# Multi-layer transformer forward pass with several attention and gated feed-forward blocks

A Trainium2 kernel in Tile, and a series of changes to it. Each change is traced through the code, then its result is given.

Most weights arrive by DMA as chunks of up to four slabs listed in `plan`; each chunk is split into a rounded part `wh` on the scalar engine and a remainder `wl` on the vector engine, with three slots for each. Matmuls form the products with these chunks from `wh`, `wl` and the split activations `hi` and `lo`, and accumulate in PSUM banks. `take` hands out the split chunks in order, and `ahead` keeps the splitting in front of the matmuls by comparing a count of split slabs with `goal`. Attention and other side work are generators on `side`, advanced one step per `tick`, and short deferred steps wait in `later`. Tile's tracking of tile accesses orders the engines, and the closing loop holds each engine to trace order.

## The inputs

The reference program's inputs, by name, type and shape:

~~~text
x: float32 [1, 256, 1024]
mem: float32 [1, 256, 1024]
mix_norm_g: float32 [1, 1024]
w_in: float32 [1, 1024, 3072]
moba_out_g: float32 [1, 512]
diff_lambda: float32 [1, 4, 64]
diff_subln_g: float32 [1, 128]
w_out: float32 [1, 1024, 1024]
rel_bias_table: float32 [32, 12]
cross_norm_g: float32 [1, 1024]
mem_norm_g: float32 [1, 1024]
w_cq: float32 [1, 1024, 1024]
w_ck: float32 [1, 1024, 1024]
w_cv: float32 [1, 1024, 1024]
w_co: float32 [1, 1024, 1024]
ffn_norm_g: float32 [1, 1024]
w_gate: float32 [1, 1024, 2816]
w_up: float32 [1, 1024, 2816]
w_down: float32 [1, 2816, 1024]
final_norm_g: float32 [1024]
p_2: float32 [2, 1, 256, 256]
positions_2: int32 [1, 256]
mix_norm_2: float32 [2, 1024]
ffn_norm_2: float32 [2, 1024]
ffn_w_up_2: float32 [2, 1024, 5632]
ffn_conv_w_2: float32 [2, 3, 5632]
ffn_conv_b_2: float32 [2, 5632]
ffn_w_down_2: float32 [2, 2816, 1024]
ple_norm_2: float32 [2, 1024]
ple_w_gate_2: float32 [2, 1024, 1024]
ple_w_proj_2: float32 [2, 256, 1024]
hy_w_in_2: float32 [1, 1024, 2304]
hy_q_norm_2: float32 [1, 64]
hy_k_norm_2: float32 [1, 64]
hy_sinks_2: float32 [1, 8]
hy_conv_w_2: float32 [1, 3, 512]
hy_w_out_2: float32 [1, 1024, 1024]
gla_w_in_2: float32 [1, 1024, 3088]
gla_w_gate_up_2: float32 [1, 16, 512]
gla_gate_bias_2: float32 [1, 512]
gla_o_norm_2: float32 [1, 256]
gla_w_out_2: float32 [1, 1024, 1024]
~~~

## The kernel

This version passes the check below. Parts that the changes do not touch are left out, as marked.

~~~python
import math
from contextlib import ExitStack
import numpy as np
import concourse.bass as bass
import concourse.tile as tile
from concourse import mybir
from concourse._compat import with_exitstack
F32 = mybir.dt.float32
F32R = mybir.dt.float32r
I32 = mybir.dt.int32
AF = mybir.ActivationFunctionType
ALU = mybir.AluOpType
AX = mybir.AxisListType
PSUM = bass.MemoryType.PSUM
DRAM = bass.MemoryType.DRAM
P = 128
D = 1024
S = 256
DFF = 2816
EPS = 1e-6
NEG = -1e30
LAMBDA_INIT = 0.8 - 0.6 * math.exp(-0.3 * 0)
MAGIC = 12582912.0
C1 = 6.28125
C2 = float(np.float32(2 * math.pi - C1))
C3 = float(np.float32(2 * math.pi - C1 - C2))
LEVELS = (64, 32, 16, 8, 4, 2, 1)
def _constants():
    t = np.arange(P)
    ident = np.eye(P, dtype=np.float32)
    tri = (t[None, :] >= t[:, None]).astype(np.float32) / 16.0
    win = np.where(np.concatenate([t[None, :] > t[:, None], t[None, :] <= t[:, None]], 1), 0.0, NEG).astype(np.float32)
    lvl = np.zeros((P, len(LEVELS), 64), np.int32)
    for i, w in enumerate(LEVELS):
        s, u = t[:, None], t[t % (2 * w) >= w][None, :]
        lvl[:, i] = (s // (2 * w) == u // (2 * w)) & (s % (2 * w) < w)
    dist = 255 - np.arange(384)
    n = np.maximum(dist, 0)
# ... lines 39 to 41 left out
    for u in range(384):
        onehot[32 if dist[u] < 0 else bucket[u], u] = 1.0
    freq = (np.float32(10000.0) ** (-np.arange(0, 64, 2, dtype=np.float32) / np.float32(64))).astype(np.float32)
    return {
# ... lines 46 to 48 left out
def body(ctx: ExitStack, tc: tile.TileContext, a, out):
    nc = tc.nc
    const = ctx.enter_context(tc.tile_pool(name="const", bufs=1))
    wp = ctx.enter_context(tc.tile_pool(name="wp", bufs=3))
    s4 = ctx.enter_context(tc.tile_pool(name="s4", bufs=22))
    t2 = ctx.enter_context(tc.tile_pool(name="t2", bufs=10))
    sm = ctx.enter_context(tc.tile_pool(name="sm", bufs=3))
    ps = ctx.enter_context(tc.tile_pool(name="ps", bufs=4, space=PSUM))
    pa = ctx.enter_context(tc.tile_pool(name="pa", bufs=3, space=PSUM))
    po = ctx.enter_context(tc.tile_pool(name="po", bufs=1, space=PSUM))
    dr = ctx.enter_context(tc.tile_pool(name="dr", bufs=1, space=DRAM))
    uid = [0]
    def nm(p):
        uid[0] += 1
        return f"{p}{uid[0]}"
    def T4(dt=F32):
        return s4.tile([P, 1024], dt, tag="s4", name=nm("a"))
    def T4k(dt=F32):
        return T4(dt).rearrange("p (k t) -> p k t", k=4)
    def T2(dt=F32):
        return t2.tile([P, 512], dt, tag="t2", name=nm("t"))
    def SM(n, tag):
        return sm.tile([P, n], F32, tag=tag, name=nm(tag))
    def BM():
        return ps.tile([P, 512], F32, tag="mm", name=nm("mm"))
    def BA():
        return pa.tile([P, 512], F32, tag="at", name=nm("at"))
    def BO():
        return po.tile([P, 512], F32, tag="ob", name=nm("ob"))
    def bc(ap, shape):
        return ap.to_broadcast(shape)
    small = nc.gpsimd.dma_start
    ident = const.tile([P, P], F32, name="ident")
    nc.sync.dma_start(ident, a["c_ident"])
    def vec(ap):
        return ap.rearrange("(k p) -> k p", p=P)
    def row_bcast(ap, n):
        return ap.rearrange("(o n) -> o n", o=1).to_broadcast([P, n])
    def columns(dst, aps, dma=small):
        raw, o = const.tile([P, P], F32, tag="rows", bufs=4, name=nm("rows")), 0
        for ap in aps:
            dma(raw[o:o + ap.shape[0], :], ap)
            o += ap.shape[0]
        def finish():
            b = BA()
            nc.tensor.transpose(b[:, :o], raw[:o, :], ident[:o, :o])
            nc.vector.tensor_copy(dst, b[:, :o])
        return finish
    gain = {}
    def gains(items, dma=small):
        tl = const.tile([P, sum(ap.shape[0] for _, ap in items)], F32, name=nm("gain"))
        o = 0
        for n, ap in items:
            gain[n] = tl[:, o:o + ap.shape[0]]
            o += ap.shape[0]
        return columns(tl, [ap for _, ap in items], dma)
    ones = const.tile([P, P], F32, name="ones")
    nc.gpsimd.memset(ones, 1.0)
    warm = const.tile([P, 1], F32, name="warm")
    def table(func):
        nc.scalar.activation(warm, ones[:, :1], func)
    table(AF.Sqrt)
    XT = const.tile([P, 8, S], F32, name="XT")
    xin = a["x"][0].rearrange("(t p) d -> p t d", p=P)
    xtok = [T4().rearrange("p (t d) -> p t d", t=2) for _ in range(2)]
    nc.sync.dma_start(xtok[0], xin[:, :, :512])
    gains([("mix", vec(a["mix_norm_g"][0]))], nc.sync.dma_start)()
    tri = const.tile([P, P], F32, name="tri")
    win = const.tile([P, S], F32, name="win")
    lvl = const.tile([P, len(LEVELS), 64], I32, name="lvl")
    gmoba = const.tile([P, 512], F32, name="gmoba")
    ggla = const.tile([P, 256], F32, name="ggla")
    gq = const.tile([P, 64], F32, name="gq")
    gk = const.tile([P, 64], F32, name="gk")
    FC = const.tile([P, 2, 4, 44], F32, name="FC")
    plan = []
    def plan_F(groups, k0s=(0, 4), nk=8):
        for k0 in k0s:
            for cols in groups:
                segs, o = [], 0
                for src, c0, wd in cols:
                    segs.append((src, k0, c0, wd, o))
                    o += wd
                plan.append((segs, min(4, nk - k0), o))
    def plan_T(src, c0, W, nk=8):
        plan_F([[(src, c0, W)]], range(0, nk, 4), nk)
    def plan_all():
        def one(src, c0):
            plan_F([[(src, c0, 512)]])
        def both(src, order=(0, 4)):
            plan_F([[(src, 0, 512)], [(src, 512, 512)]], order)
        def ffn(up, gate0, down):
            for j in range(0, DFF, 256):
                plan_F([[(gate0[0], gate0[1] + j, 256), (up[0], up[1] + j, 256)]])
            for half in range(2):
                plan_F([[(down, half * 512, 512)]], range(0, 22, 4), 22)
# ... lines 145 to 160 left out
        for i in range(2):
# ... lines 162 to 169 left out
            ffn((wu, DFF), (wu, 0), a["ffn_w_down_2"][i])
            for c0, W in ((0, 512), (512, 256), (768, 256)) if i else ((0, 512), (512, 512)):
                plan_T(a["ple_w_gate_2"][i], c0, W)
    plan_all()
    raws, parts = {}, {}
    loads, copies, splits = [0], [0, 0], [0, 0]
    def load(part=None):
        c = loads[0]
        if c == len(plan):
            return
        segs, nk, W = plan[c]
        if part in (None, 0):
            raws[c] = wp.tile([P, 4, 512], F32, tag="wr", name=nm("wr"))
        if part in (None, 3):
            loads[0] += 1
        for src, k0, c0, wd, o in segs:
            if part is not None:
                c0, wd, o = c0 + part * P, P, part * P
            nc.sync.dma_start(
                raws[c][:, :nk, o:o + wd],
                src[k0 * P:(k0 + nk) * P, c0:c0 + wd].rearrange("(k p) c -> p k c", p=P),
            )
    def split_first(f):
        if f == 0:
            parts[0] = tuple(wp.tile([P, 4, 512], F32R, tag=g, name=nm(g)) for g in ("wh", "wl"))
        split(*(z[:, :, f * P:(f + 1) * P] for z in (raws[0], *parts[0])))
        if f == 3:
            copies[0] = splits[0] = 1
            load()
    def step(at):
        c, k = at
        at[:] = [c, k + 2] if k + 2 < plan[c][1] else [c + 1, 0]
        return c, slice(k, k + 2), plan[c][2]
    def copy_next():
        if copies[0] < len(plan):
            c, ks, W = step(copies)
            if ks.start == 0:
                parts[c] = tuple(wp.tile([P, 4, 512], F32R, tag=g, name=nm(g)) for g in ("wh", "wl"))
            nc.scalar.copy(parts[c][0][:, ks, :W], raws[c][:, ks, :W])
    def split_next():
        if copies == splits:
            copy_next()
        c, ks, W = step(splits)
        wh, wl = parts[c]
        nc.vector.tensor_sub(wl[:, ks, :W], raws[c][:, ks, :W], wh[:, ks, :W])
        if splits[1] == 0:
            load()
    use = [0]
    def take():
        use[0] += 1
        return parts[use[0] - 1]
    lag = [0.0]
    def ease(n):
        lag[0] = min(lag[0] + n, 5)
    def ahead(q):
        i = use[0] - 1
        if i == 0:
            return
        cum = [sum(x[1] for x in plan[:c]) for c in (i + 2, i + 3)]
        goal = cum[0] + (q + 1) * (cum[1] - cum[0]) // 4 - max(4 - i, 0) - int(lag[0])
        lag[0] = max(lag[0] - 0.34, 0)
        while splits[0] < len(plan) and sum(x[1] for x in plan[:splits[0]]) + splits[1] + 1 < goal:
            split_next()
            if copies == splits and splits[1]:
                copy_next()
    def split(src, hi, lo):
        nc.scalar.copy(hi, src)
        nc.vector.tensor_sub(lo, src, hi)
    later = []
    def after(n, f):
        later.append([n, f])
    def quarter():
        for x in list(later):
            x[0] -= 1
            if x[0] <= 0:
                later.remove(x)
                x[1]()
    def flush():
        while later:
            quarter()
    side = []
    def tick():
        while side:
            try:
                next(side[0])
                return
            except StopIteration:
                side.pop(0)
    def drain():
        while side:
            tick()
    def group_F(h, groups=1, k0s=(0, 4), nk=8, done=None, late=0):
        banks = [[BM() for _ in range(2)] for _ in range(groups)]
        n, tot = [[0, 0] for _ in range(groups)], nk * 6
        for k0 in k0s:
            if groups > 1 and k0 != k0s[0]:
                drain()
            kn = min(4, nk - k0)
            for g in range(groups):
                wh, wl = take()
                for f in range(4):
                    ahead(f)
                    b = f // 2
                    dst = banks[g][b][:, (f % 2) * S:(f % 2) * S + S]
                    for k in range(kn):
                        hi, lo = h[k0 + k]
                        for w, x in ((wh, hi), (wh, lo), (wl, hi)):
                            nc.tensor.matmul(dst, w[:, k, f * P:(f + 1) * P], x, start=n[g][b] == 0, stop=n[g][b] == tot - 1)
# ... lines 278 to 305 left out
    def new_h():
        hs = []
        for _ in range(2):
            hi, lo = T4k(F32R), T4k(F32R)
            hs += [(hi[:, k, :], lo[:, k, :]) for k in range(4)]
        return hs
    def transposes(src, kp):
        b = v3(BA(), 2)
        for j in range(2):
            for t in range(2):
                nc.tensor.transpose(b[:, j, t * P:(t + 1) * P], src[:, t, (kp * 2 + j) * P:(kp * 2 + j + 1) * P], ident)
        return b
    def trans_in(src, h, half, kp, gn):
        b, k0 = transposes(src, kp), half * 4 + kp * 2
        for j in range(2):
            nc.scalar.activation(h[k0 + j][0], b[:, j, :], AF.Copy, scale=gn[:, k0 + j:k0 + j + 1])
        for j in range(2):
            nc.vector.scalar_tensor_tensor(h[k0 + j][1], b[:, j, :], gn[:, k0 + j:k0 + j + 1], h[k0 + j][0], ALU.mult, ALU.subtract)
    def sumsq(src, ss, half):
        for t in range(2):
            junk = T2()
            nc.scalar.activation(junk, src[:, t, :], AF.Square, accum_out=ss[:, half * 2 + t:half * 2 + t + 1])
    def rsqrt_mean(ss, n, width, tag=None, r=None):
        v, q = SM(n, "v"), SM(n, "q")
        r = SM(n, tag) if r is None else r
        nc.vector.tensor_scalar(v, ss, 1.0 / width, EPS, ALU.mult, ALU.add)
        nc.scalar.activation(q, v, AF.Sqrt)
        nc.vector.reciprocal(r, q)
        nc.vector.tensor_mul(q, r, r)
        nc.vector.tensor_mul(q, q, v)
        nc.vector.tensor_scalar(q, q, -0.5, 1.5, ALU.mult, ALU.add)
        nc.vector.tensor_mul(r, r, q)
        return r
    def rstd_of(ss, tag):
        s = SM(2, "ssum")
        nc.vector.tensor_add(s, ss[:, 0:2], ss[:, 2:4])
        return rsqrt_mean(s, 2, D, tag)
    def row_tile(tag="rbc"):
        return sm.tile([P, S], F32, tag=tag, bufs=2, name=nm(tag))
    def row_scale(r, rb):
        b = BA()
        for t in range(2):
            dg = T2()
            nc.vector.tensor_scalar(dg[:, :P], ident, r[:, t:t + 1], None, ALU.mult)
            nc.tensor.matmul(b[:, t * P:(t + 1) * P], ones, dg[:, :P], start=True, stop=True)
        nc.vector.tensor_copy(rb, b[:, :S])
# ... lines 352 to 367 left out
        def total():
            b = BA()
            for t in range(2):
                for i, z in enumerate((acc[:, :S], end[0][:, :S], end[0][:, S:])):
                    nc.tensor.matmul(b[:, t:t + 1], z[:, t * P:(t + 1) * P], ones[:, :1], start=i == 0, stop=i == 2)
            return b[:, :2]
        return square, total
    def add_in(i, bank):
        xs = XT[:, 2 * i:2 * i + 2, :].rearrange("p k t -> p (k t)")
        nc.vector.tensor_add(xs, bank, xs)
    def split_x(h, i, g):
        for k in (2 * i, 2 * i + 1):
            hi, lo = h[k]
            nc.scalar.activation(hi, XT[:, k, :], AF.Copy, scale=g[:, k:k + 1])
            nc.vector.scalar_tensor_tensor(lo, XT[:, k, :], g[:, k:k + 1], hi, ALU.mult, ALU.subtract)
    def residual(h, nk, then, order=(0, 4)):
        def done(i, bank):
            ease(1 if nk == 8 else 2)
            add_in(i, bank)
            then(i)
            if i == 1:
                table(AF.Sqrt)
# ... lines 390 to 394 left out
    def norm_hook(g):
        h = new_h()
        square, total = squares()
        def hook(i):
            split_x(h, i, g)
            square(i)
        return h, total, hook
    def norm_rest(total, rows=True, at=(4, 7)):
        rs, rbc = SM(2, "rs"), row_tile() if rows else None
        after(at[0], lambda: rsqrt_mean(total(), 2, D, r=rs))
        if rows:
            after(at[1], lambda: row_scale(rs, rbc))
        return rs, rbc
    def v3(b, n):
        return b.rearrange("p (j t) -> p j t", j=n)
    def rb2(rb, n=2):
        return rb.unsqueeze(1).to_broadcast([P, n, S])
    h, ss = new_h(), SM(4, "ss")
    load(0)
    load(1)
    nc.sync.dma_start(xtok[1], xin[:, :, 512:])
    load(2)
    load(3)
    load()
    load()
    tab = const.tile([64, 12], F32, name="tab")
    nc.gpsimd.memset(tab[32:33], NEG)
    oneh, lamr = T2(), T2()
    small(tab[:32], a["rel_bias_table"])
    small(oneh[:33, :384], a["c_onehot"])
    small(lamr[:, :256], row_bcast(a["diff_lambda"][0].rearrange("a b -> (a b)"), 256))
    rs, rbc = SM(2, "rs"), row_tile()
    def x_in(i):
        nc.vector.tensor_copy(XT[:, 2 * i:2 * i + 2, :], transposes(xtok[i // 2], i % 2))
    x_in(0)
    x_in(1)
    split_first(0)
    split_x(h, 0, gain["mix"])
    split_x(h, 1, gain["mix"])
    def start():
        split_first(1)
        yield
        split_first(2)
        x_in(2)
        sumsq(xtok[0], ss, 0)
        split_x(h, 2, gain["mix"])
        yield
        split_first(3)
        x_in(3)
        split_x(h, 3, gain["mix"])
        yield
        split_next()
        sumsq(xtok[1], ss, 1)
        split_next()
        yield
        s = SM(2, "ssum")
        nc.vector.tensor_add(s, ss[:, 0:2], ss[:, 2:4])
        rsqrt_mean(s, 2, D, r=rs)
        yield
        yield
        row_scale(rs, rbc)
        yield
        bias_rows()
        yield
        more_gains()
        yield
        lambdas()
    side.append(start())
    bias = []
    def bias_rows():
        rb_ps = BA()
        nc.tensor.matmul(rb_ps[:12, :384], tab[:33, :], oneh[:33, :384], start=True, stop=True)
        rrow = T2()
        nc.vector.tensor_scalar(rrow[:12, :384], rb_ps[:12, :384], 8.0, None, ALU.mult)
        for g in range(3):
            skew = dr.tile([4, P, 384], F32, name=nm("skew"))
            small(skew, rrow[4 * g:4 * g + 4, :384].unsqueeze(1).to_broadcast([4, P, 384]))
            bias.append(T4k())
            small(bias[g], bass.AP(skew.tensor, skew.offset + 127, [[383, P], [P * 384, 4], [1, S]]))
    small(gmoba, row_bcast(a["moba_out_g"][0], 512))
    more_gains = gains([("sub", vec(a["diff_subln_g"][0])), ("mem", vec(a["mem_norm_g"][0])), ("cross", vec(a["cross_norm_g"][0])), ("ffn", vec(a["ffn_norm_g"][0])),
           ("fin", vec(a["final_norm_g"]))]
          + [(f"{k}{i}", vec(a[f"{k}_norm_2"][i])) for i in range(2) for k in ("mix", "ffn", "ple")]
          + [("hyc", a["hy_conv_w_2"][0].rearrange("t (k p) -> (t k) p", p=P))])
    def scaled(dst, bank, rb, n, scale=None):
        if scale is None:
            nc.vector.tensor_mul(dst, v3(bank, n), rb2(rb, n))
        else:
            nc.vector.scalar_tensor_tensor(dst, v3(bank, n), scale, rb2(rb, n), ALU.mult, ALU.mult)
    def proj_F(h, rb, scale=None, late=0):
        o = T4k()
        group_F(h, done=lambda b, bank: scaled(o[:, 2 * b:2 * b + 2, :], bank, rb, 2, scale), late=late)
        return o
    def proj_T(h, W, r):
        banks = group_T(h, W)
        o = T4()[:, :2 * W].rearrange("p (t w) -> p t w", t=2)
        for t in range(2):
            nc.scalar.activation(o[:, t, :], banks[t][:, :W], AF.Copy, scale=r[:, t:t + 1])
        return o
    def half_rows(tl, hd):
        return tl[(hd % 2) * 64:(hd % 2) * 64 + 64, hd // 2, :]
    def scores(t, heads, qf, kf, bf, init, nmx, sums):
        n = S if t else P
        per = 512 // n
        heads = sorted(heads, key=lambda x: x % 2)
        outs = {}
        for h0 in range(0, len(heads), per):
            hs = heads[h0:h0 + per]
            b = BA()
            for j, hd in enumerate(hs):
                nc.tensor.matmul(b[:, j * n:(j + 1) * n], qf(hd)[:, t * P:(t + 1) * P], kf(hd)[:, :n],
                                 start=True, stop=True)
            lg = T2()
            for j, hd in enumerate(hs):
                nc.vector.tensor_tensor_reduce(
                    lg[:, j * n:(j + 1) * n], b[:, j * n:(j + 1) * n], bf(hd)[:, S - n:], -0.125,
                    init(hd), ALU.add, ALU.min, nmx[:, hd:hd + 1])
            for j, hd in enumerate(hs):
                nc.scalar.activation(lg[:, j * n:(j + 1) * n], lg[:, j * n:(j + 1) * n], AF.Exp, scale=-1.0,
                                     bias=nmx[:, hd:hd + 1], accum_out=sums[:, hd:hd + 1])
                outs[hd] = lg[:, j * n:(j + 1) * n]
        return outs
# ... lines 517 to 542 left out
    def attend(score, mid, vf, dv, post, dst, g=None):
        def pv(ob, pts):
            for hd, blocks in pts.items():
                for s, pt in enumerate(blocks):
                    nc.tensor.matmul(ob[:, hd * dv:(hd + 1) * dv], pt, vf(hd, s), start=s == 0, stop=s == len(blocks) - 1)
        st = [(SM(8, "nmx"), SM(8, "sums"), SM(8, "rc")) for _ in range(2)]
        lo, hi, al = range(4), range(4, 8), range(8)
        e0 = score(1, lo, st[1])
        yield
        yield
        e1 = score(1, hi, st[1])
        yield
        m0 = mid(1, lo, e0, st[1])
        yield
        p0 = probs_T(1, m0)
        yield
        m1 = mid(1, hi, e1, st[1])
        yield
        p1 = probs_T(1, m1)
        yield
        e2 = score(0, al, st[0])
        yield
        ob = BO()
        pv(ob, p0)
        yield
        m2 = mid(0, al, e2, st[0])
        pv(ob, p1)
        yield
        o1 = post(1, st[1], ob)
        yield
        p2 = probs_T(0, m2)
        yield
        yield
        trans_out(o1, dst, 1, g)
        ob = BO()
        pv(ob, p2)
        yield
        o0 = post(0, st[0], ob)
        yield
        yield
        yield
        trans_out(o0, dst, 0, g)
# ... lines 585 to 593 left out
    nlam = const.tile([P, 1], F32, name="nlam")
    def lambdas():
        lv = lamr[:, :256].rearrange("p (a b c) -> p a b c", a=2, b=2)
        lp = lamr[:, 256:384].rearrange("p (a c) -> p a c", a=2)
        nc.vector.tensor_mul(lp, lv[:, :, 0, :], lv[:, :, 1, :])
        lsum = SM(2, "lsum")
        nc.vector.tensor_reduce(lsum, lp, AX.X, ALU.add)
        nc.scalar.activation(lsum, lsum, AF.Exp)
        nc.vector.scalar_tensor_tensor(nlam, lsum[:, 1:2], -LAMBDA_INIT, lsum[:, 0:1], ALU.add, ALU.subtract)
# ... lines 603 to 617 left out
    side.append(attend(
        lambda t, hs, st: scores(t, hs, lambda x: half_rows(qa, x), lambda x: half_rows(ka, x),
                                 lambda x: bias[x // 4][:, x % 4, :], lambda x: 3e38, st[0], st[1]),
        lambda t, hs, e, st: {x: e[x] for x in hs},
        lambda x, s: va[:, s, x * 64:(x + 1) * 64], 64, moba_post, mixA))
    memt = [T4().rearrange("p (t d) -> p t d", t=2) for _ in range(2)]
    for half in range(2):
        small(memt[half], a["mem"][0].rearrange("(t p) d -> p t d", p=P)[:, :, half * 512:(half + 1) * 512])
    qb = proj_F(h, rbc)
    kb = proj_F(h, rbc)
    hm, ssm, rsm, rbm = new_h(), SM(4, "ssm"), SM(2, "rsm"), row_tile("rbm")
    def memory():
        for half in range(2):
            for kp in range(2):
                trans_in(memt[half], hm, half, kp, gain["mem"])
                yield
            sumsq(memt[half], ssm, half)
# ... lines 635 to 639 left out
        row_scale(rsm, rbm)
    side.append(memory())
    vb = proj_T(h, 512, rs)
    drain()
    mixB = (T4k(F32R), T4k(F32R))
    def diff_mid(t, hs, e, st):
        nmx, sums, rc = st
        a0, n = hs[0], len(hs)
        nc.vector.reciprocal(rc[:, a0:a0 + n], sums[:, a0:a0 + n])
        pd = {}
        for hd in range(a0 // 2, (a0 + n) // 2):
            m0, m1 = 2 * hd, 2 * hd + 1
            nc.vector.tensor_scalar(e[m1], e[m1], rc[:, m1:m1 + 1], nlam, ALU.mult, ALU.mult)
            nc.vector.scalar_tensor_tensor(e[m0], e[m0], rc[:, m0:m0 + 1], e[m1], ALU.mult, ALU.add)
            pd[hd] = e[m0]
        return pd
    def diff_post(t, st, ob):
        o3 = v3(ob, 4)
        r4 = head_norm(o3, 4, P, 1.0 - LAMBDA_INIT, "r4")
        o = T2()
        nc.vector.tensor_mul(v3(o, 4), o3, bc(r4.unsqueeze(2), [P, 4, P]))
        return o
    side.append(attend(
        lambda t, hs, st: scores(t, hs, lambda x: half_rows(qb, x), lambda x: half_rows(kb, x),
                                 lambda x: bias[2][:, x // 2, :], lambda x: 3e38, st[0], st[1]),
        diff_mid, lambda x, s: vb[:, s, x * P:(x + 1) * P], P, diff_post, mixB, gain["sub"]))
    KT = [proj_F(hm, rbm, late=0 if c else 2) for c in range(2)]
    V = [proj_T(hm, 512, rsm) for _ in range(2)]
    drain()
    mix = [(tl[0][:, k, :], tl[1][:, k, :]) for tl in (mixA, mixB) for k in range(4)]
    h, total, hook = norm_hook(gain["cross"])
    residual(mix, 8, hook)
    rs, rbc = norm_rest(total)
    oc = [(T4k(F32R), T4k(F32R)) for _ in range(2)]
    def cross(c, q):
        nmx, sums, rc = SM(4, "cn"), SM(4, "cs"), SM(4, "cr")
        def score(hd):
            sb = v3(BA(), 2)
            for t in range(2):
                for k in range(2):
                    nc.tensor.matmul(sb[:, t, :], q[:, 2 * hd + k, t * P:(t + 1) * P], KT[c][:, 2 * hd + k, :],
                                     start=k == 0, stop=k == 1)
            nc.vector.tensor_reduce(nmx[:, 2 * hd:2 * hd + 2], sb, AX.X, ALU.max, negate=True)
# ... lines 683 to 689 left out
        def norm(hd, pr):
            for t in range(2):
                i = 2 * hd + t
                nc.vector.tensor_scalar(pr[:, t * S:(t + 1) * S], pr[:, t * S:(t + 1) * S], rc[:, i:i + 1], None, ALU.mult)
        def pT(pr):
            b = BA()
            for s in range(2):
                for t in range(2):
                    nc.tensor.transpose(b[:, (s * 2 + t) * P:(s * 2 + t + 1) * P], pr[:, (t * 2 + s) * P:(t * 2 + s + 1) * P], ident)
            pt = T2()
            nc.scalar.copy(pt, b)
            return pt
        def pv(hd, pt):
            ob = v3(BA(), 2)
            for k in range(2):
                for s in range(2):
                    nc.tensor.matmul(ob[:, k, :], V[c][:, s, hd * S + k * P:hd * S + (k + 1) * P], pt[:, s * S:(s + 1) * S],
                                     start=s == 0, stop=s == 1)
            split(ob, oc[c][0][:, 2 * hd:2 * hd + 2, :], oc[c][1][:, 2 * hd:2 * hd + 2, :])
# ... lines 709 to 730 left out
    def new_gu():
        tiles = [(T4k(F32R), T4k(F32R)) for _ in range(6)]
        return tiles, [(tiles[k // 4][0][:, k % 4, :], tiles[k // 4][1][:, k % 4, :]) for k in range(22)]
    def put_pair(p, tiles, j):
        hi, lo = tiles[j // 4]
        k = j % 4
        split(v3(p, 2), hi[:, k:k + 2, :], lo[:, k:k + 2, :])
# ... lines 738 to 751 left out
    pos_i = const.tile([P, 2], I32, name="pos_i")
    small(pos_i, a["positions_2"][0].rearrange("(t p) -> p t", p=P))
    freq = const.tile([P, 32], F32, name="freq")
# ... lines 755 to 757 left out
    sink = const.tile([P, 8], F32, name="sink")
    small(sink, row_bcast(a["hy_sinks_2"][0], 8))
    pos = const.tile([P, 2], F32, name="pos")
    nsink = const.tile([P, 8], F32, name="nsink")
    halfpi = const.tile([P, 1], F32, name="halfpi")
    nc.gpsimd.memset(halfpi, math.pi / 2)
    cosn = const.tile([P, 2, 32], F32, name="cosn")
    sinn = const.tile([P, 2, 32], F32, name="sinn")
# ... lines 766 to 791 left out
    gcomb = const.tile([P, 8], F32, name="gcomb")
# ... lines 793 to 795 left out
    def hook_both(i):
        hook(i)
        square(i)
# ... lines 799 to 802 left out
        def stats():
            rsqrt_mean(total(), 2, D, r=rs)
            b = total2()
            nc.vector.tensor_mul(rq, rs, rs)
            nc.vector.tensor_mul(rq, rq, b)
            rsqrt_mean(rq, 2, D, r=rs2)
            nc.vector.tensor_mul(rt, rs, rs2)
        def scale(k):
            nc.vector.scalar_tensor_tensor(XT[:, k, :], XT[:, k, :], gain["fin"][:, k:k + 1], rbf, ALU.mult, ALU.mult)
# ... lines 812 to 823 left out
    for t in range(2):
        nc.scalar.activation(qr[t][:, 512:640], bk[t][:, :P], AF.Copy, scale=rt[:, t:t + 1])
        nc.scalar.activation(vs[:, t, :], bk[t][:, P:2 * P], AF.Copy, scale=rt[:, t:t + 1])
    qT = T4k()
    kT = T2().rearrange("p (k t) -> p k t", k=2)
    def rotate():
        rots = []
        for t in range(2):
# ... lines 832 to 845 left out
            x1, x2 = q3[:, :, :32], q3[:, :, 32:]
            for u, (p, q, op) in enumerate(((x1, x2, ALU.subtract), (x2, x1, ALU.add))):
                yield
                tmp = T2()[:, :320].rearrange("p (h d) -> p h d", h=10)
                o = r3[:, :, u * 32:u * 32 + 32]
                nc.vector.tensor_mul(o, p, cb_)
                nc.vector.tensor_mul(tmp, q, sb_)
                nc.vector.tensor_tensor(o, o, tmp, op)
            kd = T2()[:, :256].rearrange("p (v u d) -> p v u d", v=2, u=2)
            for u in range(2):
                nc.vector.tensor_copy(kd[:, :, u, :], r3[:, 8:10, :])
            rots.append((rot, kd))
            yield
        for t in range(2):
            rot, kd = rots[t]
            b = v3(BA(), 4)
            for k in range(4):
                nc.tensor.transpose(b[:, k, :], rot[:, k * P:(k + 1) * P], ident)
            nc.scalar.copy(qT[:, :, t * P:(t + 1) * P], b)
            b = BA()[:, :S].rearrange("p (k t) -> p k t", k=2)
            for k in range(2):
                nc.tensor.transpose(b[:, k, :], kd[:, k].rearrange("p u d -> p (u d)"), ident)
            nc.scalar.copy(kT[:, :, t * P:(t + 1) * P], b)
            yield
    def swa_post(t, st, ob):
        nmx, sums, rc = st
        es = SM(8, "es")
        nc.vector.tensor_add(es, sink, nmx)
        nc.scalar.activation(es, es, AF.Exp)
        nc.vector.tensor_add(es, es, sums)
        nc.vector.reciprocal(rc, es)
        o = T2()
        nc.vector.tensor_mul(o.rearrange("p (h d) -> p h d", h=8), v3(ob, 8), bc(rc.unsqueeze(2), [P, 8, 64]))
        return o
    mixA = (T4k(F32R), T4k(F32R))
    mixB = (T4k(F32R), T4k(F32R))
    side.append(rotate())
    side.append(attend(
        lambda t, hs, st: scores(t, hs, lambda x: half_rows(qT, x),
                                 lambda x: kT[(x % 2) * 64:(x % 2) * 64 + 64, x // 4, :],
                                 lambda x: win, lambda x: nsink[:, x:x + 1], st[0], st[1]),
        lambda t, hs, e, st: {x: e[x] for x in hs},
        lambda x, s: vs[:, s, (x // 4) * 64:(x // 4) * 64 + 64], 64, swa_post, mixA))
    pt0 = T2().rearrange("p (t d) -> p t d", t=2)
    small(pt0, a["p_2"][0, 0].rearrange("(t p) d -> p t d", p=P))
    rbc2 = row_tile("rbm")
    nc.vector.tensor_mul(rbc2, rbc, rbc)
    cc = proj_F(h, rbc2)
    def conv_in(b, bank):
        c2 = cc[:, 2 * b:2 * b + 2, :]
        nc.vector.tensor_mul(c2, v3(bank, 2), c2)
    group_F(h, done=conv_in)
    cy = T4k()
    for k in range(4):
        wc = [gain["hyc"][:, 4 * i + k:4 * i + k + 1] for i in range(3)]
        nc.scalar.activation(cy[:, k, :], cc[:, k, :], AF.Copy, scale=wc[2])
        nc.vector.scalar_tensor_tensor(cy[:, k, 1:], cc[:, k, :S - 1], wc[1], cy[:, k, 1:], ALU.mult, ALU.add)
        nc.vector.scalar_tensor_tensor(cy[:, k, 2:], cc[:, k, :S - 2], wc[0], cy[:, k, 2:], ALU.mult, ALU.add)
    nc.vector.tensor_mul(cy, cy, rb2(rbc, 4))
    def conv_out(b, bank):
        c2 = cy[:, 2 * b:2 * b + 2, :]
        nc.vector.tensor_mul(c2, v3(bank, 2), c2)
        split(c2, mixB[0][:, 2 * b:2 * b + 2, :], mixB[1][:, 2 * b:2 * b + 2, :])
    group_F(h, done=conv_out)
    mix = [(tl[0][:, k, :], tl[1][:, k, :]) for tl in (mixA, mixB) for k in range(4)]
    def ple_prep(pt):
        hi, lo = T2(F32R).rearrange("p (k t) -> p k t", k=2), T2(F32R).rearrange("p (k t) -> p k t", k=2)
# ... lines 913 to 918 left out
    def ple_proj(i, h):
        pp = [T4(), T4()]
        for c in range(2):
            banks = group_F(h, 1, (0,), 2)[0] if i == 0 else group_T(h, 512, 2)
            for t in range(2):
                nc.scalar.copy(pp[c][:, t * 512:(t + 1) * 512] if i == 0 else pp[t][:, c * 512:(c + 1) * 512], banks[t])
        return pp
# ... lines 926 to 928 left out
    def thin(dt=F32):
        return T2(dt)[:, :128].rearrange("p (k c) -> p k c", k=8)
    gw = a["gla_w_in_2"][0]
    thins = []
    def gate_weights():
        thins.extend((thin(), thin(F32R), thin(F32R)))
        small(thins[0], gw[:, 2048:2064].rearrange("(k p) c -> p k c", p=P))
        after(4, lambda: split(*thins))
    def conv_ffn(i, mixh, pt, order, nxt_gain):
# ... lines 938 to 981 left out
        flush()
        h, total, hook = norm_hook(gain[f"ple{i}"])
        residual(gu, 22, hook)
        rs, rbc = norm_rest(total, nxt_gain is not None)
        if nxt_gain is not None:
            gate_weights()
            h2, total2, hook2 = norm_hook(nxt_gain)
            def done(b, bank):
                g = T2()
                scaled(v3(g, 2), bank, rbc, 2)
                nc.scalar.activation(g, g, AF.Sigmoid)
                nc.vector.tensor_mul(g, g, pp[b // 2][:, (b % 2) * 512:(b % 2) * 512 + 512])
                add_in(b, g)
                hook2(b)
            for c in range(2):
                group_F(h, done=lambda b, bank, c=c: done(2 * c + b, bank), late=0 if c else 2)
            return h2, total2
        xo = [T4(), T4()]
        def back():
            for t in range(2):
                for c in range(2):
                    b = v3(BA(), 4)
                    for k in range(4):
                        nc.tensor.transpose(b[:, k, :], XT[:, c * 4 + k, t * P:(t + 1) * P], ident)
                    nc.scalar.copy(v3(xo[t][:, c * 512:(c + 1) * 512], 4), b)
                    yield
        side.append(back())
        for c0, W in ((0, 512), (512, 256), (768, 256)):
            banks = group_T(h, W)
            drain()
            for t in range(2):
                g = T2()[:, :W]
                xs = xo[t][:, c0:c0 + W]
                nc.scalar.activation(g, banks[t][:, :W], AF.Sigmoid, scale=rs[:, t:t + 1])
                nc.vector.tensor_mul(g, g, pp[t][:, c0:c0 + W])
                nc.vector.tensor_add(xs, xs, g)
                nc.sync.dma_start(out[0, t * P:(t + 1) * P, c0:c0 + W], xs)
    h, total = conv_ffn(0, mix, pt0, (4, 0), gain["mix1"])
    rs, rbc = norm_rest(total)
    gub = T2()
    small(gub[:16, :], a["gla_w_gate_up_2"][0])
    small(gub[16:17, :], a["gla_gate_bias_2"])
    glr = T2()[:, :S]
    nc.gpsimd.memset(glr[:32], 1.0)
    b = BA()
    for k in range(8):
        hi, lo = h[k]
        for i, (w, x) in enumerate(((thins[1], hi), (thins[1], lo), (thins[2], hi))):
            nc.tensor.matmul(b[:16, :S], w[:, k, :], x, start=k == 0 and i == 0, stop=k == 7 and i == 2)
    after(7, lambda: nc.vector.tensor_mul(glr[:16], b[:16, :S], rbc[:16]))
    gT = T4k()
    def decays():
        la, zs = [], []
        for t in range(2):
            z = BA()
            nc.tensor.matmul(z, glr[:17, t * P:(t + 1) * P], gub[:17, :], start=True, stop=True)
            e = T2()
            nc.scalar.activation(e, z, AF.Abs)
            nc.scalar.activation(e, e, AF.Exp, scale=-1.0)
            zs.append((z, e))
        yield
        for z, e in zs:
            w1 = T2()
            nc.vector.tensor_scalar(w1, e, 1.0, None, ALU.add)
            nc.vector.scalar_tensor_tensor(w1, w1, -1.0, e, ALU.add, ALU.subtract)
            nc.vector.scalar_tensor_tensor(w1, z, 0.0, w1, ALU.min, ALU.add)
            nc.scalar.activation(e, e, AF.Ln, bias=1.0)
            nc.vector.tensor_sub(w1, w1, e)
            la.append(w1)
            yield
        table(AF.Exp)
        yield
        for t in range(2):
            b = v3(BA(), 4)
            for hd in range(4):
                nc.tensor.matmul(b[:, hd, :], la[t][:, hd * P:(hd + 1) * P], tri, start=True, stop=True)
            nc.scalar.copy(gT[:, :, t * P:(t + 1) * P], b)
            yield
    q = proj_F(h, rbc, 128 ** -0.5, late=2)
    side.append(decays())
    k_ = proj_F(h, rbc)
    drain()
    St, Sx = [T2(), T2()], T2()
    def halves(tl, w):
        v = tl.rearrange("p k t -> p (k t)").rearrange("p (n u w) -> p n u w", u=2, w=w)
        return v[:, :, 0, :], v[:, :, 1, :]
    def second(ap, w):
        return ap.rearrange("p h (n u w) -> p h n u w", u=2, w=w)[:, :, :, 1, :]
    def level(w):
        E = T4k()
        g0, g1 = halves(gT, w)
        e0, e1 = halves(E, w)
        n = 512 // w
        mid = bc(g0[:, :, w - 1:w], [P, n, w])
        nc.vector.tensor_sub(e0, mid, g0)
        if w == 128:
            nc.scalar.activation(e0, e0, AF.Exp)
            nc.scalar.activation(e1, g1, AF.Exp)
        else:
            nc.vector.tensor_sub(e1, g1, mid)
            nc.scalar.activation(E, E, AF.Exp)
        yield E
        nc.vector.tensor_mul(e0, e0, halves(k_, w)[0])
        nc.vector.tensor_mul(e1, e1, halves(q, w)[1])
    def gram(w, E):
        for t in range(2) if w < 128 else (None,):
            b = v3(BA(), 4)
            for hd in range(4):
                z = (E[:, hd, :P], E[:, hd, P:]) if t is None else (E[:, hd, t * P:(t + 1) * P],) * 2
                nc.tensor.matmul(b[:, hd, :], z[0], z[1], start=True, stop=True)
            if t is None:
                nc.scalar.copy(v3(Sx, 4), b)
                continue
            m = lvl[:, LEVELS.index(w), :].rearrange("p (n w) -> p n w", w=w)
            nc.vector.copy_predicated(second(v3(St[t], 4), w), m.unsqueeze(1).to_broadcast([P, 4, 64 // w, w]), second(b, w))
    def intra():
        for t in range(2):
            b = v3(BA(), 4)
            for hd in range(4):
                nc.tensor.matmul(b[:, hd, :], k_[:, hd, t * P:(t + 1) * P], q[:, hd, t * P:(t + 1) * P], start=True, stop=True)
            nc.vector.tensor_mul(v3(St[t], 4), b, bc(ident.unsqueeze(1), [P, 4, P]))
        yield
        ws, es = (128,) + LEVELS, []
        for i in range(len(ws) + 2):
            if i < len(ws):
                lv = level(ws[i])
                es.append((ws[i], next(lv), lv))
                yield
            if 0 < i <= len(ws):
                for _ in es[i - 1][2]:
                    pass
                yield
            if i > 1:
                gram(*es[i - 2][:2])
                yield
    so = [T4(), T4()]
    mixA = (T4k(F32R), T4k(F32R))
    mixB = (T4k(F32R), T4k(F32R))
    def outputs(c):
        ys = []
        for t in (1, 0):
            ob = v3(BA(), 2)
            for j in range(2):
                hd = 2 * c + j
                if t == 1:
                    nc.tensor.matmul(ob[:, j, :], v3(Sx, 4)[:, hd, :], vv[c][:, 0, j * 256:(j + 1) * 256], start=True, stop=False)
                nc.tensor.matmul(ob[:, j, :], v3(St[t], 4)[:, hd, :], vv[c][:, t, j * 256:(j + 1) * 256], start=t == 0, stop=True)
            r2 = head_norm(ob, 2, 256, 1.0, "r2")
            y = T2()
            for j in range(2):
                nc.vector.scalar_tensor_tensor(y[:, j * 256:(j + 1) * 256], ob[:, j, :], r2[:, j:j + 1],
                                               so[t][:, c * 512 + j * 256:c * 512 + (j + 1) * 256], ALU.mult, ALU.mult)
            ys.append((t, y))
            yield
        for t, y in ys:
            trans_out(y, (mixA, mixB)[c], t)
            yield
    side.append(intra())
    pt1 = T2().rearrange("p (t d) -> p t d", t=2)
    small(pt1, a["p_2"][1, 0].rearrange("(t p) d -> p t d", p=P))
    vv = [proj_T(h, 512, rs) for _ in range(2)]
    for c in range(2):
        banks = group_T(h, 512)
        for t in range(2):
            sl = so[t][:, c * 512:(c + 1) * 512]
            nc.scalar.activation(sl, banks[t], AF.Silu, scale=rs[:, t:t + 1])
            nc.vector.tensor_mul(v3(sl, 2), v3(sl, 2), bc(ggla.unsqueeze(1), [P, 2, 256]))
        side.append(outputs(c))
    while len(side) > 1:
        tick()
    mix = [(tl[0][:, k, :], tl[1][:, k, :]) for tl in (mixA, mixB) for k in range(4)]
    conv_ffn(1, mix, pt1, (0, 4), None)
    last = {}
    for ins in list(nc.cur_bb.bb.instructions):
        if ins.engine in last:
            tc.add_manual_dep(ins, last[ins.engine], mybir.DependencyInfo(mybir.DependencyClass.NoSync, mybir.DependencyReason.DATA),
                              reason="trace order")
        last[ins.engine] = ins.name
_INS = [
# ... lines 1161 to 1167 left out
def kernel(**inputs):
# ... lines 1169 to 1174 left out
    for name, arr in host.items():
        arrays[f"in_{name}_dram"] = arr
        aps[name] = nc.dram_tensor(f"in_{name}_dram", arr.shape, mybir.dt.from_np(arr.dtype), kind="ExternalInput").ap()
    out = nc.dram_tensor("out_0_dram", (1, S, D), F32, kind="ExternalOutput").ap()
# ... lines 1179 to 1183 left out
~~~

## The check

Each version is built for the chip and then run in the instruction-level simulator with its race detector on. The run must end, and the outputs must be finite and agree with the reference within bounds. A version can fail by a data race (a PSUM bank conflict among them), a semaphore race, a deadlock, NaN or inf, wrong values, a read of memory that it has not written, or a refusal by the build. The simulator fills memory that was never written with NaN and refuses most reads of bytes that still belong to an earlier tile. Tile gives a tile its slot at its first write; tiles of one tag take their slots in the order in which the code first writes them, while other ready work may be reordered; a deadlock over slots is found when the kernel is built.

## Change 1, to the kernel above

~~~diff
--- before.py
+++ after.py
@@ -117,6 +117,7 @@
     win = const.tile([P, S], F32, name="win")
     lvl = const.tile([P, len(LEVELS), 64], I32, name="lvl")
     gmoba = const.tile([P, 512], F32, name="gmoba")
+    gsub = const.tile([P, P], F32, name="gsub")
     ggla = const.tile([P, 256], F32, name="ggla")
     gq = const.tile([P, 64], F32, name="gq")
     gk = const.tile([P, 64], F32, name="gk")
@@ -198,22 +199,23 @@
             load()
     def step(at):
         c, k = at
-        at[:] = [c, k + 2] if k + 2 < plan[c][1] else [c + 1, 0]
-        return c, slice(k, k + 2), plan[c][2]
+        at[:] = [c, k + 1] if k + 1 < plan[c][1] else [c + 1, 0]
+        return c, k, plan[c][2]
     def copy_next():
         if copies[0] < len(plan):
-            c, ks, W = step(copies)
-            if ks.start == 0:
+            c, k, W = step(copies)
+            if k == 0:
                 parts[c] = tuple(wp.tile([P, 4, 512], F32R, tag=g, name=nm(g)) for g in ("wh", "wl"))
-            nc.scalar.copy(parts[c][0][:, ks, :W], raws[c][:, ks, :W])
+            nc.scalar.copy(parts[c][0][:, k, :W], raws[c][:, k, :W])
     def split_next():
-        if copies == splits:
-            copy_next()
-        c, ks, W = step(splits)
-        wh, wl = parts[c]
-        nc.vector.tensor_sub(wl[:, ks, :W], raws[c][:, ks, :W], wh[:, ks, :W])
-        if splits[1] == 0:
-            load()
+        if splits[0] < len(plan):
+            if copies == splits:
+                copy_next()
+            c, k, W = step(splits)
+            wh, wl = parts[c]
+            nc.vector.tensor_sub(wl[:, k, :W], raws[c][:, k, :W], wh[:, k, :W])
+            if splits[1] == 0:
+                load()
     use = [0]
     def take():
         use[0] += 1
~~~

The change makes `copy_next` and `split_next` handle one `k` slab per call instead of two, guards `split_next` against running past `plan`, and declares a tile `gsub`. Two things are to be checked: whether `parts[1]` is fully written before its first matmul, given the two `split_next` calls in `start`, and whether the loop condition in `ahead` lets the last slab of the last `plan` entry be split.

In `start`, the two `split_next()` calls now write two of the four slabs of `parts[1]`. For that entry `ahead(0)` runs with `i` = 1, after `take()` and before the matmuls. With four-slab entries `goal` is 12 + 1 - 3 = 10, so the loop carries the count from 6 to 9. The matmuls on `parts[1]` need 8, and this place holds.

Every `goal` is at most `cum[1]`, hence at most the slab total N of `plan`, because the other terms only subtract. The test `splits[1] + 1 < goal` therefore makes its last call at count N - 2. Two slabs per call took that to N; one slab stops at N - 1. The early `copy_next()` has filled slab 3 of the last `wh`, but `ahead` never subtracts slab 3 into `wl`.

That entry is the `k0` = 4 half of the `ple_w_gate_2` columns from 768. With three `wl` slots, its tile reuses the slot of the entry three earlier, also four slabs of 256 columns. The last `group_T(h, W)` needs slab 3 of `wl`, where the bytes still belong to that earlier tile.

Verdict: it reads memory that it has not written, or goes out of bounds.

Result: the version read memory that it had not written, or went out of bounds.

~~~text
RuntimeError: Attempt to read data for sbuf tensor wl1347_12632 (id: 1085) accessed memory that's potentially conflicting with
  - wl1332_12506 (line 208, id: 1074)
~~~

## Change 2, to the kernel above

~~~diff
--- before.py
+++ after.py
@@ -662,7 +662,7 @@
     side.append(attend(
         lambda t, hs, st: scores(t, hs, lambda x: half_rows(qb, x), lambda x: half_rows(kb, x),
                                  lambda x: bias[2][:, x // 2, :], lambda x: 3e38, st[0], st[1]),
-        diff_mid, lambda x, s: vb[:, s, x * P:(x + 1) * P], P, diff_post, mixB, gain["sub"]))
+        diff_mid, lambda x, s: vb[:, s, x * P:(x + 1) * P], P, diff_post, mixB))
     KT = [proj_F(hm, rbm, late=0 if c else 2) for c in range(2)]
     V = [proj_T(hm, 512, rsm) for _ in range(2)]
     drain()
@@ -861,11 +861,11 @@
             b = v3(BA(), 4)
             for k in range(4):
                 nc.tensor.transpose(b[:, k, :], rot[:, k * P:(k + 1) * P], ident)
-            nc.scalar.copy(qT[:, :, t * P:(t + 1) * P], b)
+            nc.vector.tensor_copy(qT[:, :, t * P:(t + 1) * P], b)
             b = BA()[:, :S].rearrange("p (k t) -> p k t", k=2)
             for k in range(2):
                 nc.tensor.transpose(b[:, k, :], kd[:, k].rearrange("p u d -> p (u d)"), ident)
-            nc.scalar.copy(kT[:, :, t * P:(t + 1) * P], b)
+            nc.vector.tensor_copy(kT[:, :, t * P:(t + 1) * P], b)
             yield
     def swa_post(t, st, ob):
         nmx, sums, rc = st
~~~

The change drops the `gain["sub"]` argument from the second `attend` call and moves the copies into `qT` and `kT` in `rotate` from the scalar engine to the vector engine. Two things are to be checked: whether the vector copies from the `BA` banks give `qT` and `kT` the same values in a safe order, and whether `mixB` carries every factor the reference applies, `diff_subln_g` included.

In `rotate`, `b = v3(BA(), 4)` is one float32 bank filled by four transposes, and the second bank holds 256 columns from two. `nc.vector.tensor_copy` takes one PSUM input and writes float32 to SBUF. The Trainium skill's PSUM page lets VectorE read PSUM at any dtype, and a float32 copy keeps every value. Tile tracks the banks, `qT` and `kT`, so the copy waits for the transposes and `scores` waits for the copy. This place holds.

The second `attend` call has `diff_post` as `post` and `mixB` as `dst`. `diff_post` multiplies `o3` by `r4.unsqueeze(2)`, one number per token and head, broadcast over 128 channels. It applies no factor per channel. The 128-entry `gain["sub"]`, built from `vec(a["diff_subln_g"][0])`, went in as `g` to `trans_out(o1, dst, 1, g)` and `trans_out(o0, dst, 0, g)`.

Without the argument `g` is `None`, so both token halves of `mixB` leave out that gain. `mix` puts `mixB` into slabs 4 to 7 of `residual(mix, 8, hook)`: half of that contraction has wrongly weighted channels, finite and race-free, and `XT` carries the error onward.

Verdict: it gives wrong values.

Result: the version gave wrong values.

~~~text
output 0 (1, 256, 1024): relative error 1.292e+00 (under 2e-2 is asked for); farthest at (0, 241, 993): -7.512593746185303 for 8.530529975891113
~~~

## Change 3, to the kernel above

~~~diff
--- before.py
+++ after.py
@@ -117,6 +117,7 @@
     win = const.tile([P, S], F32, name="win")
     lvl = const.tile([P, len(LEVELS), 64], I32, name="lvl")
     gmoba = const.tile([P, 512], F32, name="gmoba")
+    gsub = const.tile([P, P], F32, name="gsub")
     ggla = const.tile([P, 256], F32, name="ggla")
     gq = const.tile([P, 64], F32, name="gq")
     gk = const.tile([P, 64], F32, name="gk")
@@ -198,22 +199,23 @@
             load()
     def step(at):
         c, k = at
-        at[:] = [c, k + 2] if k + 2 < plan[c][1] else [c + 1, 0]
-        return c, slice(k, k + 2), plan[c][2]
+        at[:] = [c, k + 1] if k + 1 < plan[c][1] else [c + 1, 0]
+        return c, k, plan[c][2]
     def copy_next():
         if copies[0] < len(plan):
-            c, ks, W = step(copies)
-            if ks.start == 0:
+            c, k, W = step(copies)
+            if k == 0:
                 parts[c] = tuple(wp.tile([P, 4, 512], F32R, tag=g, name=nm(g)) for g in ("wh", "wl"))
-            nc.scalar.copy(parts[c][0][:, ks, :W], raws[c][:, ks, :W])
+            nc.scalar.copy(parts[c][0][:, k, :W], raws[c][:, k, :W])
     def split_next():
-        if copies == splits:
-            copy_next()
-        c, ks, W = step(splits)
-        wh, wl = parts[c]
-        nc.vector.tensor_sub(wl[:, ks, :W], raws[c][:, ks, :W], wh[:, ks, :W])
-        if splits[1] == 0:
-            load()
+        if splits[0] < len(plan):
+            if copies == splits:
+                copy_next()
+            c, k, W = step(splits)
+            wh, wl = parts[c]
+            nc.vector.tensor_sub(wl[:, k, :W], raws[c][:, k, :W], wh[:, k, :W])
+            if splits[1] == 0:
+                load()
     use = [0]
     def take():
         use[0] += 1
@@ -228,7 +230,7 @@
         cum = [sum(x[1] for x in plan[:c]) for c in (i + 2, i + 3)]
         goal = cum[0] + (q + 1) * (cum[1] - cum[0]) // 4 - max(4 - i, 0) - int(lag[0])
         lag[0] = max(lag[0] - 0.34, 0)
-        while splits[0] < len(plan) and sum(x[1] for x in plan[:splits[0]]) + splits[1] + 1 < goal:
+        while sum(x[1] for x in plan[:splits[0]]) + splits[1] < goal:
             split_next()
             if copies == splits and splits[1]:
                 copy_next()
~~~

The change makes `copy_next` and `split_next` work on one `k` slab per call, moves the `len(plan)` test from `ahead` into `split_next`, drops the `+ 1` from the loop condition, and declares `gsub`. Two things are to be checked: whether the loop in `ahead` ends with every slab of `plan` split, and whether `parts[1]` is complete before its first matmul, given the two `split_next` calls in `start`.

`goal` never exceeds `cum[1]`, and `cum[1]` never exceeds the slab total N. Each pass of the loop advances `splits` by one slab, so the test `sum(...) + splits[1] < goal` is false by count N and the loop ends. The `lag` arithmetic is untouched, so each call has the `goal` it has in the kernel above. There, pairs stop at the even one of `goal` and `goal - 1`; here the count reaches `goal` itself, so after every call with `i` above 0 it is never behind. Pairs finish the last entry only if `goal` reaches N, since N - 1 would stop them at N - 2. That same `goal` now splits the last slab.

Nor does it run too far. `goal` is at most `sum(plan[:i+3])`, so entries `i` to `i + 2` fill the three `wh` and `wl` slots, and the matmuls on entry `i - 1` are already traced. The early `copy_next()` runs only while `splits[1]` is not 0, so it stays inside the entry being split.

The two calls in `start` bring the count to 4 + 2 = 6. While `i` is 0, `ahead` returns and only `parts[0]` is used. At `i` = 1, `ahead(0)` precedes the matmuls with `goal` 12 + 1 - 3 = 10 for four-slab entries, past the 8 that complete `parts[1]`. `gsub` is not written by the change and takes no slot.

Verdict: it passes the check.

Result: the version passed the check.
